# Hymba-style layer: masked attention and delta-rule recurrence with gated output projection

A Trainium2 kernel in Tile, and a series of changes to it. Each change is traced through the code, then its result is given.

The kernel normalises 512 tokens of width 2048, projects them tile by tile on TE as three float32r high/low products per 128-row weight block, and feeds two branches: softmax attention and a chunked recurrence over eight head pairs. `tc.manual_schedule()` keeps the order of the code, and the Python loop itself interleaves the work: `run_main` issues the main matmuls, and `step`/`pump` serve the generators `pre`, `subst`, `scan`, `att` and `gate_g` on a virtual clock in microseconds. `pump` serves a generator at most once per step when its wait is positive, and the cost that one generator yields is also taken off the waits of the others. `pre(p)` builds a pair's factors, `subst(p)` inverts the 32-column diagonal blocks on V, and `scan(p)` walks eight chunks in PSUM. Tile orders the engines and gives out slots, among them 7 of `k4` for `F`, `mq`, `Mp` and later `vt{t}`, 4 of `mm` for the main accumulators and 2 of `raw` for weight loads.

## The inputs

The reference program's inputs, by name, type and shape:

~~~text
x: float32 [1, 512, 2048]
norm_g: float32 [1, 2048]
w_in: float32 [1, 2048, 8480]
shift_mu: float32 [1, 3360]
w0: float32 [1, 1024]
w2: float32 [1, 64, 1024]
a0: float32 [1, 1024]
a2: float32 [1, 64, 1024]
g2: float32 [1, 160, 1024]
k_k: float32 [1, 1024]
k_a: float32 [1, 1024]
r_k: float32 [1, 16, 64]
lnx_g: float32 [1, 1024]
lnx_b: float32 [1, 1024]
w_out: float32 [1, 2048, 2048]
final_g: float32 [2048]
~~~

## The kernel

This version passes the check below.

~~~python
import math
from contextlib import ExitStack
import numpy as np
import concourse.bass as bass
import concourse.tile as tile
from concourse import mybir
from concourse.masks import make_identity
from concourse._compat import with_exitstack
F32 = mybir.dt.float32
F32R = mybir.dt.float32r
I32 = mybir.dt.int32
AF = mybir.ActivationFunctionType
ALU = mybir.AluOpType
AX = mybir.AxisListType
PSUM = bass.MemoryType.PSUM
DRAM = bass.MemoryType.DRAM
P = 128
T = 512
D = 2048
KT = D // P
NP = 8
C = 64
NCH = T // C
KAPPA = math.exp(-0.5)
EPS = 1e-5
LNX_EPS = 64e-5
VB = 352
PV = {}
_o = 0
for _n, _c in (("mu", 25), ("mu_gl", 2), ("w0", 8), ("a0", 8), ("k_k", 8), ("k_a", 8),
               ("r_k", 8), ("lnx_g", 8), ("lnx_b", 8), ("norm_g", 16)):
    PV[_n] = _o
    _o += _c
NPV = _o
@with_exitstack
def hymba_kernel(ctx: ExitStack, tc: tile.TileContext, xT, x, wa, wb, wo, pv, w2a2, g2, fg,
                 cst, rope, amask, bmask, out):
    nc = tc.nc
    ctx.enter_context(tc.manual_schedule())
    V, S, G, TE = nc.vector, nc.scalar, nc.gpsimd, nc.tensor
    hp = ctx.enter_context(tc.tile_pool(name="hp", bufs=1))
    cp = ctx.enter_context(tc.tile_pool(name="cp", bufs=1))
    wp = ctx.enter_context(tc.tile_pool(name="wp", bufs=3))
    kp = ctx.enter_context(tc.tile_pool(name="kp", bufs=1))
    sp = ctx.enter_context(tc.tile_pool(name="sp", bufs=4))
    pm = ctx.enter_context(tc.tile_pool(name="pm", bufs=4, space=PSUM))
    pp = ctx.enter_context(tc.tile_pool(name="pp", bufs=4, space=PSUM))
    dp = ctx.enter_context(tc.tile_pool(name="dp", bufs=1, space=DRAM))
    K2N, K4N, RAWN, AHEAD = 22, 7, 2, 2
    def k2(shape, name, dt=F32):
        return kp.tile(shape, dt, tag="k2", bufs=K2N, name=name)
    def k4(shape, name, dt=F32):
        return kp.tile(shape, dt, tag="k4", bufs=K4N, name=name)
    def ps(name, shape=(P, 512)):
        return pp.tile(list(shape), F32, tag="ps", name=name)
    def small(shape, name, bufs=12, dt=F32):
        return sp.tile(shape, dt, tag=f"s{shape[1]}", bufs=bufs, name=name)
    pvt = cp.tile([P, NPV], F32, name="pvt")
    nc.scalar.dma_start(pvt, pv)
    def col(n, i):
        return pvt[:, PV[n] + i:PV[n] + i + 1]
    csts = cp.tile([P, 386], F32, name="csts")
    nc.scalar.dma_start(csts, cst)
    ident = csts[:, 0:128]
    maskmq = csts[:, 128:256]
    bones = csts[:, 256:384]
    hb2 = csts[:, 384:386]
    bmt = cp.tile([P, T], F32, name="bmt")
    nc.scalar.dma_start(bmt, bmask)
    dm = cp.tile([P, 256], F32, name="dm")
    nc.scalar.dma_start(dm, amask[:, 1280:1536])
    ones = cp.tile([P, P], F32, name="ones")
    V.memset(ones, 1.0)
    hw0 = cp.tile([P, 16], F32, name="hw0")
    V.tensor_scalar(hw0, pvt[:, PV["w0"]:PV["w0"] + 16], 0.5, None, ALU.mult)
    hth, htl = [], []
    rstd = cp.tile([P, T], F32, name="rstd")
    rtok = cp.tile([P, 4], F32, name="rtok")
    kt_b, xt_b = [], []
    def prologue():
        acc = k2([P, T], "acc")
        feed.load()
        for k in range(KT):
            xk = k2([P, T], f"xk{k}")
            nc.sync.dma_start(xk, xT[k])
            if k == 7:
                feed.load()
            hh = hp.tile([P, T], F32R, tag=f"hh{k}", name=f"hh{k}")
            hl = hp.tile([P, T], F32R, tag=f"hl{k}", name=f"hl{k}")
            S.activation(hh, xk, AF.Copy, scale=col("norm_g", k))
            V.scalar_tensor_tensor(hl, xk, col("norm_g", k), hh.bitcast(F32), ALU.mult, ALU.subtract)
            if k == 0:
                G.tensor_tensor(acc, xk, xk, ALU.mult)
                feed.split(0)
                feed.split(1)
            else:
                sq = k2([P, T], f"xsq{k}")
                S.activation(sq, xk, AF.Square)
                G.tensor_tensor(acc, acc, sq, ALU.add)
            if k == 7:
                feed.split(0)
                feed.split(1)
                feed.load()
                feed.load()
            hth.append(hh)
            htl.append(hl)
        start(rms(acc), 8.0)
        for i in range(2):
            kts = []
            for h in range(2):
                kt = cp.tile([P, NCH, C], F32, name=f"kt{i}{h}")
                G.tensor_copy(kt[H[h]], ident[H[h], H[h]][:, None, :].to_broadcast([64, NCH, C]))
                kts.append(kt)
            kt_b.append(kts)
            xt = cp.tile([P, NCH, C], F32, name=f"xtf{i}")
            G.memset(xt, 0.0)
            xt_b.append(xt)
    def rms(acc):
        pr = ps("pr")
        TE.matmul(pr, ones, acc, start=True, stop=True)
        V.tensor_scalar(rstd, pr, 1.0 / D, EPS, ALU.mult, ALU.add)
        prt = ps("prt")
        for t in range(4):
            TE.matmul(prt[:, t:t + 1], acc[:, t * P:(t + 1) * P], ones[:, 0:1], start=True, stop=True)
        V.tensor_scalar(rtok, prt[:, 0:4], 1.0 / D, EPS, ALU.mult, ALU.add)
        S.activation(rstd, rstd, AF.Sqrt)
        S.activation(rtok, rtok, AF.Sqrt)
        V.reciprocal(rstd, rstd)
        V.reciprocal(rtok, rtok)
        yield 0.9, 0.0
    chunks = []
    class Feeder:
        def __init__(self):
            self.loaded = self.split_done = self.taken = 0
            self.raw, self.hl = {}, {}
        def load(self):
            i = self.loaded
            if i >= len(chunks):
                return
            self.loaded += 1
            src, shape, name = chunks[i]
            n = shape[1] * shape[2]
            raw = wp.tile([P, 1024], F32, tag="raw", bufs=RAWN, name=f"raw{i}_{name}")
            nc.sync.dma_start(raw[:, :n].rearrange("p (a b) -> p a b", b=shape[2]), src)
            self.raw[i] = raw
        def split(self, part, nparts=2):
            i = self.split_done
            if i >= len(chunks) or i not in self.raw:
                return
            src, shape, name = chunks[i]
            n = shape[1] * shape[2]
            if part == 0:
                self.hl[i] = (wp.tile([P, 1024], F32R, tag="whi", name=f"whi{i}"),
                              wp.tile([P, 1024], F32R, tag="wlo", name=f"wlo{i}"))
            hi, lo = self.hl[i]
            sl = slice(part * n // nparts, (part + 1) * n // nparts)
            raw = self.raw[i]
            S.activation(hi[:, sl], raw[:, sl], AF.Copy)
            V.tensor_tensor(lo[:, sl], raw[:, sl], hi[:, sl].bitcast(F32), ALU.subtract)
            if part == nparts - 1:
                self.split_done += 1
                del self.raw[i]
        def get(self):
            i = self.taken
            self.taken += 1
            src, shape, name = chunks[i]
            n = shape[1] * shape[2]
            hi, lo = self.hl.pop(i)
            return (hi[:, :n].rearrange("p (a b) -> p a b", b=shape[2]),
                    lo[:, :n].rearrange("p (a b) -> p a b", b=shape[2]))
        def tick(self, j):
            if self.split_done < self.taken + AHEAD:
                if j in (1, 3):
                    self.split(j // 2)
            if j == 4 and self.loaded < self.split_done + RAWN:
                self.load()
    feed = Feeder()
    sides = []
    deferred = []
    def spend(us):
        for s_ in sides:
            s_[1] -= us
    def pump(us):
        spend(us)
        for s_ in list(sides):
            while s_[1] <= 0:
                try:
                    cost, wait = next(s_[0])
                except StopIteration:
                    sides.remove(s_)
                    break
                s_[1] = 0
                spend(cost)
                s_[1] = wait
    def start(gen, wait=0.0):
        sides.append([gen, wait])
    def after(n, fn):
        deferred.append([n, fn])
    def step(us):
        for d_ in list(deferred):
            d_[0] -= 1
            if d_[0] <= 0:
                deferred.remove(d_)
                d_[1]()
        pump(us)
    items = []
    def add_a(nt, name, fn):
        for kc in range(2):
            chunks.append((wa[nt, :, kc * 8:kc * 8 + 8, :], (P, 8, P), name))
        items.append(("a", name, fn))
    def add_v(b, fn):
        for kc in range(8):
            chunks.append((wb[b, :, kc * 2:kc * 2 + 2, :], (P, 2, VB), f"v{b}"))
        items.append(("v", b, fn))
    def add_o(nb, fn):
        for kc in range(8):
            chunks.append((wo[nb, :, kc * 2:kc * 2 + 2, :], (P, 2, 512), f"o{nb}"))
        items.append(("o", nb, fn))
    def add_call(fn):
        items.append(("c", None, fn))
    def run_main():
        for kind, name, fn in items:
            if kind == "c":
                fn()
            elif kind == "a":
                acc_ps = pm.tile([P, T], F32, tag="mm", name=f"mm_{name}")
                for kc in range(2):
                    hi, lo = feed.get()
                    for kk in range(8):
                        k = kc * 8 + kk
                        TE.matmul(acc_ps, hi[:, kk, :], hth[k], start=(k == 0), stop=False)
                        step(0.216)
                        TE.matmul(acc_ps, hi[:, kk, :], htl[k], start=False, stop=False)
                        step(0.216)
                        TE.matmul(acc_ps, lo[:, kk, :], hth[k], start=False, stop=(k == KT - 1))
                        feed.tick(kk)
                        step(0.216)
                after(2, lambda f=fn, a=acc_ps: f(a))
            else:
                n = VB if kind == "v" else 512
                pool, tag = (pp, "ps") if kind == "o" and name % 2 else (pm, "mm")
                acc_ps = [pool.tile([P, 512], F32, tag=tag, name=f"m{kind}{name}{t}") for t in range(4)]
                hs_, ls_ = (hth, htl) if kind == "v" else (mh, ml)
                for kc in range(8):
                    hi, lo = feed.get()
                    for kk in range(2):
                        k = kc * 2 + kk
                        for t in range(4):
                            o = acc_ps[t][:, 0:n]
                            tsl = slice(t * P, (t + 1) * P)
                            us = 0.216 * n / 512
                            TE.matmul(o, hs_[k][:, tsl], hi[:, kk, :], start=(k == 0), stop=False)
                            step(us)
                            TE.matmul(o, hs_[k][:, tsl], lo[:, kk, :], start=False, stop=False)
                            step(us)
                            TE.matmul(o, ls_[k][:, tsl], hi[:, kk, :], start=False, stop=(k == KT - 1))
                            feed.tick(kk * 4 + t)
                            step(us)
                after(2, lambda f=fn, a=acc_ps: f(a))
    def drain():
        while sides or deferred:
            step(1.0)
    def shift_evac(src, mu, name, rows=P, scaled=True):
        u = k2([P, T + 1], f"u_{name}")
        G.memset(u[:rows, 0:1], 0.0)
        if scaled:
            V.tensor_tensor(u[:rows, 1:T + 1], src, rstd[:rows], ALU.mult)
        else:
            S.copy(u[:rows, 1:T + 1], src)
        d = k2([P, T], f"d_{name}")
        G.tensor_tensor(d[:rows], u[:rows, 0:T], u[:rows, 1:T + 1], ALU.subtract)
        V.scalar_tensor_tensor(d[:rows], d[:rows], mu, u[:rows, 1:T + 1], ALU.mult, ALU.add)
        return d
    def flip_t(o, i, idn, row):
        if row == 0:
            TE.transpose(o, i, idn)
        else:
            TE.matmul(o, i, idn, start=True, stop=True)
    spill = {}
    def spill_out(key, t):
        d = dp.tile([P, T], F32, name=f"sp_{key}")
        nc.sync.dma_start(d, t)
        spill[key] = d
    H = [slice(0, 64), slice(64, 128)]
    state = {}
    scanned = set()
    def c3(t):
        return t.rearrange("p (c t) -> p c t", t=C)
    def pre(p, r, k, v):
        kt, xt = kt_b[p % 2], xt_b[p % 2]
        pc = slice(p * P, (p + 1) * P)
        wsl = cp.tile([P, P], F32, tag="w2a2s", bufs=2, name=f"w2a2_{p}")
        nc.sync.dma_start(wsl, w2a2[:, pc])
        kk = k2([P, T], f"kk{p}")
        S.activation(kk, k, AF.Copy, scale=col("k_k", p))
        sq = k2([P, T], f"sq{p}")
        S.activation(sq, kk, AF.Square)
        yield 0.0, 2.0
        pw = ps(f"pw{p}")
        TE.matmul(pw, wsl[0:64], tl[0:64], start=True, stop=True)
        sw = k2([P, T], f"sw{p}")
        S.activation(sw, pw, AF.Tanh, bias=hw0[:, p:p + 1], scale=0.5)
        V.tensor_scalar(sw, sw, 0.5, 0.5, ALU.mult, ALU.add)
        yield 0.86, 0.6
        pa = ps(f"pa{p}")
        TE.matmul(pa, wsl[64:128], tl[64:128], start=True, stop=True)
        a = k2([P, T], f"a{p}")
        S.activation(a, pa, AF.Tanh, bias=hw0[:, 8 + p:9 + p], scale=0.5)
        cum = k2([P, T], f"cum{p}")
        V.tensor_tensor_scan(cum, bmt, sw, 0.0, ALU.mult, ALU.add)
        V.tensor_scalar(a, a, 0.5, 0.5, ALU.mult, ALU.add)
        yield 0.86, 0.6
        pss = ps(f"pss{p}")
        TE.matmul(pss[0:2], hb2, sq, start=True, stop=True)
        W = k2([P, NCH, C + 1], f"W{p}")
        G.memset(W[:, :, 0:1], 1.0)
        S.activation(W[:, :, 1:C + 1], c3(cum), AF.Exp, scale=-KAPPA)
        wi = k2([P, NCH, C], f"wi{p}")
        S.activation(wi, c3(cum), AF.Exp, scale=KAPPA)
        sss = k2([2, T], f"sss{p}")
        S.copy(sss, pss[0:2])
        yield 0.86, 0.6
        ssd = dp.tile([2, T], F32, name=f"ssd{p}")
        nc.sync.dma_start(ssd, sss)
        ssb = sp.tile([P, 32], F32, tag="ssb", bufs=2, name=f"ssb{p}")
        for g in range(4):
            nc.sync.dma_start(ssb[32 * g:32 * g + 32, :], ssd.rearrange("h (b t) -> (h b) t", t=32))
        bt = k2([P, T], f"bt{p}")
        V.tensor_tensor(bt, kk, a, ALU.mult)
        while p >= 2 and p - 2 not in scanned:
            yield 0.0, 0.6
        wc = small([P, NCH], f"wc{p}")
        V.tensor_copy(wc[:, :, None], W[:, :, C:C + 1])
        F = [k4([P, NCH, P], f"F{h}_{p}") for h in range(2)]
        for h in range(2):
            G.tensor_tensor(F[h][H[h], :, C:P], c3(r)[H[h]], W[H[h], :, 1:C + 1], ALU.mult)
        for h in range(2):
            V.scalar_tensor_tensor(F[h][H[h], :, 0:C], c3(kk)[H[h]], -1.0, W[H[h], :, 0:C], ALU.mult, ALU.mult)
        V.tensor_tensor(c3(bt), c3(bt), wi, ALU.mult)
        yield 0.0, 1.3
        V.tensor_scalar(a, a, -1.0, col("k_a", p), ALU.add, ALU.mult)
        V.scalar_tensor_tensor(k, a, 1.0, k, ALU.add, ALU.mult)
        ktl = k2([P, T], f"ktl{p}")
        V.tensor_tensor(c3(ktl), c3(k), wi, ALU.mult)
        V.scalar_tensor_tensor(r, r, col("r_k", p), k, ALU.mult, ALU.mult)
        yield 0.0, 2.5
        mq = k4([P, NCH, P], f"mq{p}")
        mb = maskmq[:, None, :].to_broadcast([P, 4, P])
        for q in range(2):
            g1 = ps(f"g1_{p}{q}", (P, 4, P))
            for c4 in range(4):
                c = 4 * q + c4
                for h in range(2):
                    TE.matmul(g1[H[h], c4, :], bt[H[h], c * C:(c + 1) * C], F[h][H[h], c, :], start=True, stop=True)
            V.tensor_tensor(mq[:, 4 * q:4 * q + 4, :], g1, mb, ALU.mult)
            yield 1.0, 0.65
        md = dp.tile([2, NCH, 2, 32, 32], F32, name=f"md{p}")
        for h in range(2):
            for b in range(2):
                r0 = 64 * h + 32 * b
                nc.sync.dma_start(md[h, :, b].rearrange("c s t -> s c t"), mq[r0:r0 + 32, :, 32 * b:32 * b + 32])
        Mp = k4([P, 32, 32], f"Mp{p}")
        for g in range(4):
            nc.sync.dma_start(Mp[32 * g:32 * g + 32], md.rearrange("h c b s t -> (h c b) s t"))
        start(subst(p, Mp, ssb, xt), 6.0)
        for q in range(2):
            g2_ = ps(f"g2_{p}{q}", (P, 4, P))
            for c4 in range(4):
                c = 4 * q + c4
                for h in range(2):
                    TE.matmul(g2_[H[1 - h], c4, :], ktl[H[h], c * C:(c + 1) * C], F[h][H[h], c, :], start=True, stop=True)
            for h in range(2):
                V.tensor_tensor(F[h][H[1 - h], 4 * q:4 * q + 4, :], g2_[H[1 - h]], mb[H[1 - h]], ALU.mult)
            yield 1.0, 0.65
        A = [k2([P, NCH, C], f"A{h}_{p}") for h in range(2)]
        btok = k2([P, NCH, C], f"btok{p}")
        def tok(src, flip, name):
            t_ps = ps(name, (P, NCH, C))
            for c in range(NCH):
                for h in range(2):
                    ho = H[1 - h] if flip else H[h]
                    flip_t(t_ps[ho, c, :], src[H[h], c * C:(c + 1) * C], ident[H[h], H[h]], ho.start)
            return t_ps
        t_ps = tok(bt, False, f"tb{p}")
        S.copy(btok, t_ps)
        yield 0.8, 0.65
        t_ps = tok(ktl, True, f"tk{p}")
        for h in range(2):
            S.copy(kt[h][H[1 - h]], t_ps[H[1 - h]])
        yield 0.8, 0.65
        t_ps = tok(v, True, f"tv{p}")
        for h in range(2):
            S.copy(A[h][H[1 - h]], t_ps[H[1 - h]])
            G.memset(A[h][H[h], 0, :], 0.0)
        yield 0.8, 0.65
        pb = ps(f"pb{p}")
        TE.matmul(pb, bones, r, start=True, stop=True)
        bn = k2([P, T], f"bn{p}")
        V.tensor_tensor(bn, pb, v, ALU.mult)
        state[p] = dict(F=F, mq=mq, A=A, btok=btok, kt=kt, xt=xt, wc=wc, bn=bn)
        yield 0.86, 0.0
    def subst(p, Mp, ssb, xt):
        rn2 = sp.tile([P, 32], F32, tag="rn2", bufs=2, name=f"rn2_{p}")
        V.tensor_scalar(rn2, ssb, 1e-24, None, ALU.max)
        V.reciprocal(rn2, rn2)
        V.tensor_tensor(Mp, Mp, rn2[:, None, :].to_broadcast([P, 32, 32]), ALU.mult)
        XT = sp.tile([P, 8, 32], F32, tag="XT", bufs=2, name=f"XT{p}")
        tmp = sp.tile([P, 8, 32], F32, tag="Xtmp", bufs=2, name=f"Xtmp{p}")
        V.tensor_tensor(XT, dm.rearrange("p (c t) -> p c t", t=32), rn2[:, None, :].to_broadcast([P, 8, 32]), ALU.mult)
        yield 0.0, 1.5
        for j in range(31):
            n = 31 - j
            V.tensor_tensor(tmp[:, :, j + 1:32], XT[:, :, j:j + 1].to_broadcast([P, 8, n]),
                            Mp[:, j, j + 1:32][:, None, :].to_broadcast([P, 8, n]), ALU.mult)
            V.tensor_tensor(XT[:, :, j + 1:32], XT[:, :, j + 1:32], tmp[:, :, j + 1:32], ALU.add)
            if j % 2:
                yield 0.0, 0.6
        xd = dp.tile([2, NCH, 2, 32, 32], F32, name=f"xd{p}")
        xdf = xd.rearrange("h c b s t -> (h c b) s t")
        for g in range(4):
            nc.sync.dma_start(xdf[:, 8 * g:8 * g + 8, :], XT[32 * g:32 * g + 32])
        for h in range(2):
            for b in range(2):
                r0 = 64 * h + 32 * b
                nc.sync.dma_start(xt[r0:r0 + 32, :, 32 * b:32 * b + 32], xd[h, :, b].rearrange("c s t -> s c t"))
        yield 0.0, 7.0
        start(scan(p))
    HOP = 0.64
    def scan(p):
        st = state.pop(p)
        F, mq, A, btok, kt, xt, wc = (st[n] for n in ("F", "mq", "A", "btok", "kt", "xt", "wc"))
        Y = ps(f"Y{p}", (P, NCH, C))
        for c in range(NCH):
            sc = ps(f"sc{p}_{c}")
            for h in range(2):
                TE.matmul(sc[H[h], 0:64], F[h][:, c, 0:C], A[h][:, c, :], start=True, stop=True)
            R = small([P, C], f"R{p}_{c}")
            S.copy(R, sc[:, 0:64])
            yield 0.15, HOP
            for h in range(2):
                TE.matmul(sc[H[h], 64:128], xt[H[h], c, :], R[H[h]], start=True, stop=True)
            Tt = small([P, C], f"T{p}_{c}")
            V.tensor_copy(Tt, sc[:, 64:128])
            yield 0.15, HOP
            for h in range(2):
                TE.matmul(sc[H[h], 128:192], mq[64 * h:64 * h + 32, c, 0:C], Tt[64 * h:64 * h + 32, :], start=True, stop=True)
            Pt = small([P, C], f"P{p}_{c}")
            S.copy(Pt, sc[:, 128:192])
            yield 0.15, HOP
            for h in range(2):
                r0 = 64 * h + 32
                TE.matmul(sc[H[h], 192:256], xt[r0:r0 + 32, c, :], Pt[r0:r0 + 32, :], start=True, stop=True)
            U = small([P, C], f"U{p}_{c}")
            V.tensor_tensor(U, sc[:, 192:256], Tt, ALU.add)
            for h in range(2):
                TE.matmul(Y[H[h], c, :], F[h][:, c, C:P], A[h][:, c, :], start=True, stop=False)
            yield 0.3, HOP
            if c < NCH - 1:
                for h in range(2):
                    TE.matmul(sc[H[h], 256:320], kt[h][:, c, :], A[h][:, c, :], start=True, stop=False)
                for h in range(2):
                    TE.matmul(sc[H[h], 256:320], btok[H[h], c, :], U[H[h]], start=False, stop=True)
                V.tensor_scalar(A[0][H[0], c + 1, :], sc[H[0], 256:320], wc[H[0], c:c + 1], None, ALU.mult)
                S.activation(A[1][H[1], c + 1, :], sc[H[1], 256:320], AF.Copy, scale=wc[H[1], c:c + 1])
            for h in range(2):
                TE.matmul(Y[H[h], c, :], mq[H[h], c, C:P], U[H[h]], start=False, stop=True)
            yield 0.45, HOP
        scanned.add(p)
        mean = small([P, NCH], f"mean{p}")
        V.tensor_reduce(mean, Y, AX.X, ALU.add)
        V.tensor_scalar(mean, mean, -1.0 / 64, None, ALU.mult)
        yc = k2([P, NCH, C], f"yc{p}")
        V.tensor_tensor(yc, Y, mean[:, :, None].to_broadcast([P, NCH, C]), ALU.add)
        ysq = k2([P, NCH, C], f"ysq{p}")
        S.activation(ysq, yc, AF.Square)
        yield 0.0, 1.9
        var = small([P, NCH], f"var{p}")
        V.tensor_reduce(var, ysq, AX.X, ALU.add)
        V.tensor_scalar(var, var, 1.0 / 64, LNX_EPS, ALU.mult, ALU.add)
        yield 0.0, 0.6
        rs = yield from rsqrt(var, f"gn{p}")
        V.tensor_tensor(yc, yc, rs[:, :, None].to_broadcast([P, NCH, C]), ALU.mult)
        yield 0.0, 1.3
        pt = ps(f"yT{p}", (P, NCH, C))
        for c in range(NCH):
            for h in range(2):
                flip_t(pt[H[h], c, :], yc[H[h], c, :], ident[H[h], H[h]], 64 * h)
        yb = k2([P, T], f"yb{p}")
        S.activation(yb, pt.rearrange("p c t -> p (c t)"), AF.Identity, bias=col("lnx_b", p), scale=col("lnx_g", p))
        G.tensor_tensor(yb, yb, st["bn"], ALU.add)
        yield 0.8, 2.5
        spill_out(f"y{p}", yb)
    def rsqrt(vv, name):
        n = vv.shape[1]
        t = small([P, n], f"rt_{name}")
        y = small([P, n], f"ry_{name}")
        V.tensor_scalar(t.bitcast(I32), vv.bitcast(I32), 1, None, ALU.logical_shift_right)
        V.tensor_scalar(y.bitcast(I32), t.bitcast(I32), -1.0, float(0x5F3759DF), ALU.mult, ALU.add)
        for _ in range(4):
            V.tensor_tensor(t, y, y, ALU.mult)
            V.tensor_tensor(t, t, vv, ALU.mult)
            V.tensor_scalar(t, t, -0.5, 1.5, ALU.mult, ALU.add)
            V.tensor_tensor(y, y, t, ALU.mult)
            yield 0.0, 0.6
        return y
    rp, am = [], []
    def att_consts():
        for i in range(2):
            c_ = k2([P, T], f"rope{i}")
            nc.sync.dma_start(c_, rope[i])
            G.tensor_tensor(c_, c_, rstd, ALU.mult)
            rp.append(c_)
        for i, (o_, n_) in enumerate(((0, 384), (384, 384), (768, 512))):
            m_ = k2([P, T], f"am{i}")
            nc.sync.dma_start(m_[:, 0:n_], amask[:, o_:o_ + n_])
            am.append(m_)
    def att_mask(t):
        return (am[0][:, 0:128], am[0][:, 128:384], am[1][:, 0:384], am[2])[t]
    vt = []
    glt = {}
    def v_alloc():
        for t in range(4):
            vt.append(k4([P, 3 * VB], f"vt{t}"))
    def v_evac(b, acc_ps):
        for t in range(4):
            dst = vt[t][:, b * VB:(b + 1) * VB]
            if t % 2:
                S.activation(dst, acc_ps[t][:, 0:VB], AF.Copy, scale=rtok[:, t:t + 1])
            else:
                V.tensor_scalar(dst, acc_ps[t][:, 0:VB], rtok[:, t:t + 1], None, ALU.mult)
        if b == 2:
            start(gl32(), 1.5)
    def sig(dst, src):
        S.activation(dst, src, AF.Tanh, scale=0.5)
        V.tensor_scalar(dst, dst, 0.5, 0.5, ALU.mult, ALU.add)
    def gl32():
        pg = ps("pg32")
        for t in range(4):
            TE.transpose(pg[0:32, t * P:(t + 1) * P], vt[t][:, 1024:1056], ident)
        d = shift_evac(pg[0:32], col("mu_gl", 1)[0:32], "gl32", rows=32, scaled=False)
        g = cp.tile([32, T], F32, name="sgl32")
        sig(g, d[0:32])
        glt[1] = g
        yield 0.4, 0.0
    rots = {}
    def rope_evac(g, i, p_):
        j, half = divmod(i, 2)
        m = rots.setdefault((g, j), {})
        if half == 0:
            for n, rr in ((0, 0), (3, 1)):
                m[n] = k2([P, T], f"m{n}_{g}{j}")
                V.tensor_tensor(m[n], p_, rp[rr], ALU.mult)
        else:
            for n, rr in ((1, 1), (2, 0)):
                m[n] = k2([P, T], f"m{n}_{g}{j}")
                V.tensor_tensor(m[n], p_, rp[rr], ALU.mult)
            G.tensor_tensor(m[0], m[0], m[1], ALU.subtract)
            G.tensor_tensor(m[2], m[2], m[3], ALU.add)
            start(assemble(g, j, (m[0], m[2])), 3.5)
    pairs = {}
    def assemble(g, j, rot):
        nm = "qk"[j]
        raws = []
        for pr_ in range(2):
            raw_ = k2([P, T], f"{nm}a_{g}{pr_}")
            for h in range(2):
                for i in range(2):
                    s0 = 32 * (2 * pr_ + h)
                    d0 = 64 * h + 32 * i
                    nc.sync.dma_start(raw_[d0:d0 + 32, :], rot[i][s0:s0 + 32, :])
            raws.append(raw_)
        yield 0.0, 4.5
        for pr_ in range(2):
            hi = k2([P, T], f"{nm}h_{g}{pr_}", F32R)
            S.activation(hi, raws[pr_], AF.Copy)
            lo = k2([P, T], f"{nm}l_{g}{pr_}", F32R)
            V.tensor_tensor(lo, raws[pr_], hi.bitcast(F32), ALU.subtract)
            pairs.setdefault(2 * g + pr_, {}).update({(nm, 0): hi, (nm, 1): lo})
            yield 0.0, 1.0
        if j == 1:
            start(att(g))
    def att(g):
        units = [(2 * g + pr_, t) for pr_ in range(2) for t in range(4)]
        po, ssb_, pts = {}, {}, {}
        for u in range(len(units) + 2):
            cost = 0.0
            if u < len(units):
                pair, t = units[u]
                tl_ = pairs[pair]
                n = max(256, 128 * (t + 1))
                nv = 128 * (t + 1)
                tsl = slice(t * P, (t + 1) * P)
                for h in range(2):
                    sc = ps(f"s{pair}{h}{t}")
                    TE.matmul(sc[:, 0:n], tl_["q", 0][H[h], tsl], tl_["k", 0][H[h], 0:n], start=True, stop=False)
                    TE.matmul(sc[:, 0:n], tl_["q", 0][H[h], tsl], tl_["k", 1][H[h], 0:n], start=False, stop=False)
                    TE.matmul(sc[:, 0:n], tl_["q", 1][H[h], tsl], tl_["k", 0][H[h], 0:n], start=False, stop=True)
                    ss = k2([P, T], f"ss{pair}{h}{t}")
                    nm = small([P, 1], f"nm{pair}{h}{t}")
                    V.tensor_tensor_reduce(ss[:, 0:nv], sc[:, 0:nv], att_mask(t), -0.125, 3.0e38,
                                           ALU.add, ALU.min, accum_out=nm)
                    den = small([P, 1], f"den{pair}{h}{t}")
                    S.activation(ss[:, 0:nv], ss[:, 0:nv], AF.Exp, bias=nm, scale=-1.0, accum_out=den)
                    ssb_[u, h] = (ss, den)
                    cost += 3 * n * 0.00042
            if 1 <= u <= len(units):
                pair, t = units[u - 1]
                nv = 128 * (t + 1)
                for h in range(2):
                    ss, den = ssb_.pop((u - 1, h))
                    pt = ps(f"pt{pair}{h}{t}")
                    for j in range(t + 1):
                        TE.transpose(pt[:, j * P:(j + 1) * P], ss[:, j * P:(j + 1) * P], ident)
                    pts_ = k2([P, T], f"pts{pair}{h}{t}")
                    S.copy(pts_[:, 0:nv], pt[:, 0:nv])
                    pts[u - 1, h] = pts_
                    cost += 0.11 * (t + 1)
            if u >= 2:
                pair, t = units[u - 2]
                tsl = slice(t * P, (t + 1) * P)
                if t == 0:
                    po[pair] = pm.tile([P, T], F32, tag="mm", name=f"po{pair}")
                for j in range(t + 1):
                    for h in range(2):
                        hd = (2 * pair + h) * 64
                        TE.matmul(po[pair][H[h], tsl], vt[j][:, hd:hd + 64], pts[u - 2, h][:, j * P:(j + 1) * P],
                                  start=(j == 0), stop=(j == t))
                    cost += 0.25
                del pts[u - 2, 0], pts[u - 2, 1]
                if t == 3:
                    o = k2([P, T], f"o{pair}")
                    S.copy(o, po.pop(pair))
                    spill_out(f"o{pair}", o)
            yield cost, 1.6
            if u < len(units):
                for h in range(2):
                    ss, den = ssb_[u, h]
                    nv = 128 * (units[u][1] + 1)
                    V.reciprocal(den, den)
                    V.tensor_scalar(ss[:, 0:nv], ss[:, 0:nv], den, None, ALU.mult)
            yield 0.0, 1.6
    g128 = cp.tile([P, T], F32, name="sgl128")
    def gl128_evac(p_):
        sig(g128, shift_evac(p_, col("mu_gl", 0), "gl128"))
    mix = [None] * 16
    yl = {}
    def fetch_y(idx, key):
        y = k2([P, T], f"yl{idx}")
        nc.sync.dma_start(y, spill[key])
        yl[idx] = y
    def gate_g(p):
        pc = slice(p * P, (p + 1) * P)
        ga = cp.tile([P, P], F32, tag="g2a", bufs=2, name=f"g2a{p}")
        gb = cp.tile([32, P], F32, tag="g2b", bufs=2, name=f"g2b{p}")
        nc.sync.dma_start(ga, g2[0:128, pc])
        nc.sync.dma_start(gb, g2[128:160, pc])
        fetch_y(8 + p, f"y{p}")
        yield 0.0, 4.0
        pg = ps(f"pg{p}")
        TE.matmul(pg, ga, g128, start=True, stop=False)
        TE.matmul(pg, gb, glt[1], start=False, stop=True)
        V.tensor_tensor(yl[8 + p], yl[8 + p], pg, ALU.mult)
        yield 1.8, 0.0
    def gate(idx, z_ps):
        y = yl.pop(idx)
        z = k2([P, T], f"zz{idx}")
        V.tensor_tensor(z, z_ps, rstd, ALU.mult)
        th = k2([P, T], f"zt{idx}")
        S.activation(th, z, AF.Tanh, scale=0.5)
        V.scalar_tensor_tensor(th, th, 1.0, z, ALU.add, ALU.mult)
        V.scalar_tensor_tensor(y, th, 0.5, y, ALU.mult, ALU.mult)
        mix[idx] = y
    KO = list(range(8, 16)) + list(range(8))
    mh, ml = [], []
    def mix_split():
        for i, f in enumerate(KO):
            h_ = hp.tile([P, T], F32R, tag=f"hh{i}", name=f"mh{f}")
            l_ = hp.tile([P, T], F32R, tag=f"hl{i}", name=f"ml{f}")
            S.activation(h_, mix[f], AF.Copy)
            V.tensor_tensor(l_, mix[f], h_.bitcast(F32), ALU.subtract)
            mh.append(h_)
            ml.append(l_)
    fgt = []
    ssq = cp.tile([P, 16], F32, name="ssq")
    yt, xr = {}, {}
    def out_evac(nb, acc_ps):
        for t in range(4):
            y = k2([P, 512], f"y{nb}{t}")
            nc.sync.dma_start(y, x[t * P:(t + 1) * P, nb * 512:(nb + 1) * 512])
            xr[nb, t] = y
        for t in range(4):
            y = xr[nb, t]
            V.tensor_tensor(y, y, acc_ps[t], ALU.add)
            sqo = k4([P, 512], f"sqo{nb}{t}")
            S.activation(sqo, y, AF.Square, accum_out=ssq[:, t * 4 + nb:t * 4 + nb + 1])
            yt[t, nb] = y
    def final():
        for t in range(4):
            rs_ = small([P, 1], f"rs{t}")
            V.tensor_reduce(rs_, ssq[:, 4 * t:4 * t + 4], AX.X, ALU.add)
            V.tensor_scalar(rs_, rs_, 1.0 / D, EPS, ALU.mult, ALU.add)
            S.activation(rs_, rs_, AF.Sqrt)
            V.reciprocal(rs_, rs_)
            for nb in range(4):
                y = yt[t, nb]
                V.scalar_tensor_tensor(y, y, rs_, fgt[nb], ALU.mult, ALU.mult)
                nc.sync.dma_start(out[t * P:(t + 1) * P, nb * 512:(nb + 1) * 512], y)
    rkv = {}
    tlh = {}
    def lora_evac(p_):
        t_ = shift_evac(p_, col("mu", 24), "lora")
        S.activation(t_[0:64], t_[0:64], AF.Tanh)
        nonlocal tl
        tl = t_
    def rkv_evac(p, which, mi, p_):
        rkv[p, which] = shift_evac(p_, col("mu", mi), f"{which}{p}")
        if which == "v":
            start(pre(p, rkv.pop((p, "r")), rkv.pop((p, "k")), rkv.pop((p, "v"))), 1.0)
    tl = None
    add_a(0, "lora", lora_evac)
    for p in range(NP):
        add_a(1 + 8 + p, f"k{p}", lambda a, p=p: rkv_evac(p, "k", 8 + p, a))
        add_a(1 + p, f"r{p}", lambda a, p=p: rkv_evac(p, "r", p, a))
        add_a(1 + 16 + p, f"v{p}", lambda a, p=p: rkv_evac(p, "v", 16 + p, a))
    add_call(v_alloc)
    for b in range(3):
        add_v(b, lambda a, b=b: v_evac(b, a))
    add_call(att_consts)
    for g in range(4):
        for i in range(4):
            add_a(25 + 4 * g + i, f"qk{g}{i}", lambda a, g=g, i=i: rope_evac(g, i, a))
    add_a(41, "gl128", gl128_evac)
    for p in range(NP):
        add_call(lambda p=p: start(gate_g(p), 3.0))
        add_a(50 + p, f"z{8 + p}", lambda a, p=p: gate(8 + p, a))
    for p in range(NP):
        add_call(lambda p=p: fetch_y(p, f"o{p}"))
        add_a(42 + p, f"z{p}", lambda a, p=p: gate(p, a))
    def pre_out():
        drain()
        mix_split()
        for nb in range(4):
            f_ = k2([P, 512], f"fg{nb}")
            nc.sync.dma_start(f_, fg[nb * 512:(nb + 1) * 512][None, :].to_broadcast([P, 512]))
            fgt.append(f_)
    add_call(pre_out)
    for nb in range(4):
        add_o(nb, lambda a, nb=nb: out_evac(nb, a))
    prologue()
    run_main()
    drain()
    final()
def _consts():
    i = np.arange(P)
    cst = np.zeros((P, 386), np.float32)
    cst[:, 0:128] = np.eye(P)
    s = (i % 64)[:, None]
    t = np.arange(64)[None, :]
    cst[:, 128:192] = t > s
    cst[:, 192:256] = t >= s
    cst[:, 256:384] = (i[:, None] // 64) == (i[None, :] // 64)
    cst[:, 384:386] = (i[:, None] // 64) == np.arange(2)[None, :]
    inv = (np.float32(10000.0) ** (-np.arange(0, 64, 2, dtype=np.float32) / np.float32(64))).astype(np.float32)
    ang = np.arange(T, dtype=np.float32)[:, None] * inv[None, :]
    rope = np.stack([np.tile(np.cos(ang).T, (4, 1)), np.tile(np.sin(ang).T, (4, 1))]).astype(np.float32)
    am = np.zeros((P, 1536), np.float32)
    o = 0
    for tt in range(4):
        tq = (tt * P + i)[:, None]
        sk = np.arange(128 * (tt + 1))[None, :]
        d = tq - sk
        c = ((d >= 0) & (d <= 128)).astype(np.float64) + ((d >= 0) & (d % 4 == 0)) + ((d >= 0) & (d % 16 == 0))
        am[:, o:o + 128 * (tt + 1)] = np.where(c > 0, 8.0 * np.log(np.maximum(c, 1.0)), -1e30)
        o += 128 * (tt + 1)
    cg = (i // 32)[:, None, None]
    cc = np.arange(8)[None, :, None]
    t32 = np.arange(32)[None, None, :]
    am[:, 1280:1536] = (t32 == cg * 8 + cc).reshape(P, 256)
    bm = np.ones((P, T), np.float32)
    bm[:, ::C] = 0.0
    return cst, rope, am, bm
def _layout(inp):
    f = {k: np.asarray(v) for k, v in inp.items()}
    A = 1024
    w = f["w_in"][0]
    base = 4 * A
    cols = []
    lo0 = base + 3 * A
    cols.append(np.arange(lo0, lo0 + 128))
    for blk in range(3):
        for p in range(8):
            cols.append(base + blk * A + p * P + np.arange(P))
    h4 = np.arange(4)[:, None]
    i32 = np.arange(32)[None, :]
    for g in range(4):
        for j in range(2):
            for half in range(2):
                cols.append((j * A + (4 * g + h4) * 64 + half * 32 + i32).reshape(-1))
    cols.append(np.arange(lo0 + 128, lo0 + 256))
    for p in range(8):
        cols.append(3 * A + p * P + np.arange(P))
    zr = base + 3 * A + 288
    for p in range(8):
        cols.append(zr + p * P + np.arange(P))
    nt = len(cols)
    cols = np.concatenate(cols)
    wa = w[:, cols].reshape(KT, P, nt, P).transpose(2, 1, 0, 3)
    vcols = np.concatenate([2 * A + np.arange(A), lo0 + 256 + np.arange(32)])
    wb = w[:, vcols].reshape(KT, P, 3, VB).transpose(2, 1, 0, 3)
    wo = f["w_out"][0].reshape(KT, P, 4, 512)
    wo = wo[list(range(8, 16)) + list(range(8))].transpose(2, 1, 0, 3)
    mu = f["shift_mu"][0]
    pv = np.zeros((P, NPV), np.float32)
    def put(n, i, v):
        pv[:len(v), PV[n] + i] = v
    for i in range(24):
        put("mu", i, mu[i * P:(i + 1) * P])
    put("mu", 24, mu[3072:3200])
    put("mu_gl", 0, mu[3200:3328])
    put("mu_gl", 1, mu[3328:3360])
    for n in ("w0", "a0", "k_k", "k_a", "lnx_g", "lnx_b"):
        for i in range(8):
            put(n, i, f[n][0][i * P:(i + 1) * P])
    rk = f["r_k"][0].reshape(-1)
    for i in range(8):
        put("r_k", i, rk[i * P:(i + 1) * P])
    for i in range(16):
        put("norm_g", i, f["norm_g"][0][i * P:(i + 1) * P])
    x = f["x"][0]
    cst, rope, am, bm = _consts()
    arrs = dict(xT=x.T.reshape(KT, P, T), x=x, wa=wa, wb=wb, wo=wo, pv=pv,
                w2a2=np.concatenate([f["w2"][0], f["a2"][0]], 0), g2=f["g2"][0], fg=f["final_g"],
                cst=cst, rope=rope, amask=am, bmask=bm)
    return {k: np.ascontiguousarray(v) for k, v in arrs.items()}
def kernel(**inputs):
    import concourse.bacc as _bacc
    from concourse.bass_utils import run_bass_kernel_spmd as _run
    arrs = _layout(inputs)
    nc = _bacc.Bacc("TRN2", target_bir_lowering=False, num_devices=1)
    arrays, args = {}, []
    for name, a in arrs.items():
        arrays[f"in_{name}_dram"] = a
        args.append(nc.dram_tensor(f"in_{name}_dram", a.shape, mybir.dt.from_np(a.dtype), kind="ExternalInput").ap())
    args.append(nc.dram_tensor("out_0_dram", (T, D), F32, kind="ExternalOutput").ap())
    with tile.TileContext(nc) as tc:
        hymba_kernel(tc, *args)
    r = _run(nc, [arrays], core_ids=[0])
    return np.asarray(r.results[0]["out_0_dram"]).reshape(1, T, D)
~~~

## The check

Each version is built for the chip and then run in the instruction-level simulator with its race detector on. The run must end, and the outputs must be finite and agree with the reference within bounds. A version can fail by a data race (a PSUM bank conflict among them), a semaphore race, a deadlock, NaN or inf, wrong values, a read of memory that it has not written, or a refusal by the build. The simulator fills memory that was never written with NaN and refuses most reads of bytes that still belong to an earlier tile. Tile gives a tile its slot at its first write; tiles of one tag take their slots in the order in which the code first writes them, while other ready work may be reordered; a deadlock over slots is found when the kernel is built.

## Change 1, to the kernel above

~~~diff
--- before.py
+++ after.py
@@ -53,7 +53,7 @@
         return kp.tile(shape, dt, tag="k4", bufs=K4N, name=name)
     def ps(name, shape=(P, 512)):
         return pp.tile(list(shape), F32, tag="ps", name=name)
-    def small(shape, name, bufs=12, dt=F32):
+    def small(shape, name, bufs=4, dt=F32):
         return sp.tile(shape, dt, tag=f"s{shape[1]}", bufs=bufs, name=name)
     pvt = cp.tile([P, NPV], F32, name="pvt")
     nc.scalar.dma_start(pvt, pv)
@@ -229,13 +229,11 @@
                     for kk in range(8):
                         k = kc * 8 + kk
                         TE.matmul(acc_ps, hi[:, kk, :], hth[k], start=(k == 0), stop=False)
-                        step(0.216)
                         TE.matmul(acc_ps, hi[:, kk, :], htl[k], start=False, stop=False)
-                        step(0.216)
                         TE.matmul(acc_ps, lo[:, kk, :], hth[k], start=False, stop=(k == KT - 1))
                         feed.tick(kk)
-                        step(0.216)
-                after(2, lambda f=fn, a=acc_ps: f(a))
+                        step(0.648)
+                after(1, lambda f=fn, a=acc_ps: f(a))
             else:
                 n = VB if kind == "v" else 512
                 pool, tag = (pp, "ps") if kind == "o" and name % 2 else (pm, "mm")
@@ -248,15 +246,12 @@
                         for t in range(4):
                             o = acc_ps[t][:, 0:n]
                             tsl = slice(t * P, (t + 1) * P)
-                            us = 0.216 * n / 512
                             TE.matmul(o, hs_[k][:, tsl], hi[:, kk, :], start=(k == 0), stop=False)
-                            step(us)
                             TE.matmul(o, hs_[k][:, tsl], lo[:, kk, :], start=False, stop=False)
-                            step(us)
                             TE.matmul(o, ls_[k][:, tsl], hi[:, kk, :], start=False, stop=(k == KT - 1))
                             feed.tick(kk * 4 + t)
-                            step(us)
-                after(2, lambda f=fn, a=acc_ps: f(a))
+                            step(0.648 * n / 512)
+                after(1, lambda f=fn, a=acc_ps: f(a))
     def drain():
         while sides or deferred:
             step(1.0)
~~~

The change cuts the default `bufs` of `small` from 12 to 4, calls `step` once per three matmuls instead of after each, and schedules evacuations with `after(1)`. Two things are to be checked: whether four `s8` slots suffice for live `wc{p}` tiles beside `mean`, `var` and the `rsqrt` tiles, and whether each `mm` slot's evacuation can complete before the matmul that reuses it.

Tag `s8` serves `wc{p}`, `mean{p}`, `var{p}` and the `t` and `y` of `rsqrt`. `wc{p}` is last read in chunk 6 of `scan(p)`, and `mean{p}` by the write of `yc`; both are issued before `var{p}` is written. While `rsqrt` iterates, the live tiles are the next pair's `wc`, `var`, `t` and `y`: four. A fifth could only be the `wc` of pair p + 2. Pair 0 comes closest: `rs` is last read five steps after `pre(2)` starts, and `wc` of pair 2 is written seven steps after. Tags `s64` and `s1` shrink too, but a chunk of `scan` has at most two of `R`, `Tt`, `Pt` and `U` live, a unit of `att` at most three of its `nm` and `den`, and neither the chunk walks of two pairs nor the units of two groups overlap.

An `a` item takes one `mm` slot, a `v` item all four. Item `v` 1's first matmuls precede `v_evac` of block 0 in the code, so TE waits for V and S. That evacuation needs four of seven `k4` slots. Within the 64 steps of `v` 0, `subst(7)` issues its last read of `Mp` in step 56. `scan(6)`, five of whose forty visits came earlier, last reads `F` in step 62 and `mq` in step 64. `v_evac` follows in step 65, so four releases are queued ahead of it and TE resumes.

Verdict: it passes the check.

Result: the version passed the check.

## Change 2, on top of change 1

~~~diff
--- before.py
+++ after.py
@@ -53,7 +53,7 @@
         return kp.tile(shape, dt, tag="k4", bufs=K4N, name=name)
     def ps(name, shape=(P, 512)):
         return pp.tile(list(shape), F32, tag="ps", name=name)
-    def small(shape, name, bufs=4, dt=F32):
+    def small(shape, name, bufs=12, dt=F32):
         return sp.tile(shape, dt, tag=f"s{shape[1]}", bufs=bufs, name=name)
     pvt = cp.tile([P, NPV], F32, name="pvt")
     nc.scalar.dma_start(pvt, pv)
@@ -408,8 +408,7 @@
             V.tensor_tensor(tmp[:, :, j + 1:32], XT[:, :, j:j + 1].to_broadcast([P, 8, n]),
                             Mp[:, j, j + 1:32][:, None, :].to_broadcast([P, 8, n]), ALU.mult)
             V.tensor_tensor(XT[:, :, j + 1:32], XT[:, :, j + 1:32], tmp[:, :, j + 1:32], ALU.add)
-            if j % 2:
-                yield 0.0, 0.6
+            yield 0.0, 0.6
         xd = dp.tile([2, NCH, 2, 32, 32], F32, name=f"xd{p}")
         xdf = xd.rearrange("h c b s t -> (h c b) s t")
         for g in range(4):
~~~

The change returns `small` to 12 buffers and makes `subst` yield after every column `j` instead of every second one. Two things are to be checked: whether the `k4` slots that `vt{t}` needs in `v_evac` are freed by work not queued behind those writes, and whether `Mp{p}` always obtains a `k4` slot while the previous pair's `subst` is still reading its own.

`v_evac` of block 0 is called in item `v` 1's first step, after three matmuls. The seven `k4` slots then belong to `F[0]`, `F[1]` and `mq` of pairs 6 and 7 and to `Mp` of pair 7. In the 48 steps after it starts, `pre(6)` needs at least nine visits and `subst(6)` thirty-four, plus waits up to 7.0, so `scan(6)` starts inside `v` 0. That item has 64 steps of 0.4455 µs. The 39 hops of 0.64 take 78 steps, less one per paid yield elsewhere, eleven of them in `pre(7)`. The 0.6 waits of `subst(7)` exceed 0.4455 + 0.15, so its columns do not fit either.

`vt0` finds no slot and V stops. `Mp` needs columns queued behind it on V. Pair 6 needs `V.tensor_copy(Tt, sc[:, 64:128])`, also behind it, and matmuls behind item `v` 1's first, which waits for the `mm` slot this write should empty. Pair 7 needs `scan(7)`. The circle is closed.

The second place holds: `pre(p)` requests `Mp{p}` on its ninth visit, polls of `scanned` not counted, when `subst(p-1)` has issued its last column.

Verdict: it deadlocks.

Result: the version deadlocked.

~~~text
DeadlockException: Deadlock detected!
Tile raw62_v1_6017 (needed by I-6018, InstDMACopy from kernel.py::144) is waiting for a slot of tag 'raw' of pool 'wp' (bufs=2); all of that tag's slots are held by raw60_v1_5883, raw61_v1_5946.
Tile mv10_5971 (needed by I-5975, InstMatmult from kernel.py::249) is waiting for a slot of tag 'mm' of pool 'pm' (bufs=4); all of that tag's slots are held by mv00_5273, mv01_5274, mv02_5275, mv03_5276.
Tile vt0_5269 (needed by I-5978, InstTensorScalarPtr from kernel.py::524) is waiting for a slot of tag 'k4' of pool 'kp' (bufs=7); all of that tag's slots are held by F0_6_4671, F0_7_5408, F1_6_4672, F1_7_5409, Mp7_5526, mq6_4745, mq7_5470.
If the tiles on a line above must be live at the same time, raise bufs= for their tag or give some of them another tag.
  line 839, in kernel: with tile.TileContext(nc) as tc:
~~~

## Change 3, on top of change 1

~~~diff
--- before.py
+++ after.py
@@ -53,7 +53,7 @@
         return kp.tile(shape, dt, tag="k4", bufs=K4N, name=name)
     def ps(name, shape=(P, 512)):
         return pp.tile(list(shape), F32, tag="ps", name=name)
-    def small(shape, name, bufs=4, dt=F32):
+    def small(shape, name, bufs=12, dt=F32):
         return sp.tile(shape, dt, tag=f"s{shape[1]}", bufs=bufs, name=name)
     pvt = cp.tile([P, NPV], F32, name="pvt")
     nc.scalar.dma_start(pvt, pv)
@@ -322,8 +322,6 @@
             nc.sync.dma_start(ssb[32 * g:32 * g + 32, :], ssd.rearrange("h (b t) -> (h b) t", t=32))
         bt = k2([P, T], f"bt{p}")
         V.tensor_tensor(bt, kk, a, ALU.mult)
-        while p >= 2 and p - 2 not in scanned:
-            yield 0.0, 0.6
         wc = small([P, NCH], f"wc{p}")
         V.tensor_copy(wc[:, :, None], W[:, :, C:C + 1])
         F = [k4([P, NCH, P], f"F{h}_{p}") for h in range(2)]
@@ -408,8 +406,7 @@
             V.tensor_tensor(tmp[:, :, j + 1:32], XT[:, :, j:j + 1].to_broadcast([P, 8, n]),
                             Mp[:, j, j + 1:32][:, None, :].to_broadcast([P, 8, n]), ALU.mult)
             V.tensor_tensor(XT[:, :, j + 1:32], XT[:, :, j + 1:32], tmp[:, :, j + 1:32], ALU.add)
-            if j % 2:
-                yield 0.0, 0.6
+            yield 0.0, 0.6
         xd = dp.tile([2, NCH, 2, 32, 32], F32, name=f"xd{p}")
         xdf = xd.rearrange("h c b s t -> (h c b) s t")
         for g in range(4):
@@ -460,7 +457,6 @@
             for h in range(2):
                 TE.matmul(Y[H[h], c, :], mq[H[h], c, C:P], U[H[h]], start=False, stop=True)
             yield 0.45, HOP
-        scanned.add(p)
         mean = small([P, NCH], f"mean{p}")
         V.tensor_reduce(mean, Y, AX.X, ALU.add)
         V.tensor_scalar(mean, mean, -1.0 / 64, None, ALU.mult)
~~~

The change restores 12 `small` buffers, makes `subst` yield after every column, and removes the `scanned` wait from `pre` and its update from `scan`. Two things are to be checked: whether `kt_b[p % 2]` and `xt_b[p % 2]` are rewritten only after `scan(p - 2)` has issued its last reads, and whether the `k4` slots for `F`, `mq`, `Mp` and `vt{t}` come free without circular waiting.

`pre(p)` rewrites `kt` on its twelfth visit with `S.copy(kt[h][H[1 - h]], t_ps[H[1 - h]])`, and `subst(p)` rewrites `xt` later. `scan(0)` issues its fortieth visit ten steps after `pre(2)` starts, ahead of both in the code, so these buffers are in order.

For `k4`, pairs 0 and 1 hold `F[0]`, `F[1]` and `mq`: six of seven slots. The last column on pair 1's `Mp` is already issued, so its slot passes to pair 2's `F[0]`. With thirty-one column yields, `scan(0)` makes visit 30 in the step where `pre(2)` starts. `pre(2)` writes `F` six steps later, after visit 36, and nothing makes it wait for the other four.

The `G.tensor_tensor` write of `F[1]` finds no slot. `V.scalar_tensor_tensor(F[h][H[h], :, 0:C], ...)` for h = 1 then stops V, a strict FIFO by the Trainium skill's page "TensorE: Matmul & The Clock Gate". Behind it stands chunk 7's `V.tensor_copy(Tt, sc[:, 64:128])`. The matmul on `Tt` cannot start, and pair 0's last reads of `F` and `mq` follow it on TE. Pair 1 needs `scan(1)`, later still. No slot is ever freed.

Verdict: it deadlocks.

Result: the version deadlocked.

~~~text
DeadlockException: Deadlock detected!
Tile F1_2_1751 (needed by I-1753, InstTensorTensor from kernel.py::329) is waiting for a slot of tag 'k4' of pool 'kp' (bufs=7); all of that tag's slots are held by F0_0_643, F0_1_1093, F0_2_1750, F1_0_644, F1_1_1094, mq0_684, mq1_1143.
Tile raw25_v3_1820 (needed by I-1821, InstDMACopy from kernel.py::144) is waiting for a slot of tag 'raw' of pool 'wp' (bufs=2); all of that tag's slots are held by raw23_r3_1577, raw24_v3_1683.
If the tiles on a line above must be live at the same time, raise bufs= for their tag or give some of them another tag.
  line 836, in kernel: with tile.TileContext(nc) as tc:
~~~
